# A change to a kernel

A Trainium2 kernel in Tile. Each change is traced through the code before it is run; then its result is given, and at the end why.

## The inputs

From the reference program:

~~~python
D_MODEL = 1024
BATCH = 1
SEQ = 256
DEPTH = 2
NSA_HEADS = 8
NSA_GROUPS = 2
NSA_HPG = NSA_HEADS // NSA_GROUPS
NSA_DK = 64
NSA_DV = 64
CMP_BLOCK = 32
CMP_STRIDE = 16
SLC_BLOCK = 64
N_SELECT = 16
WINDOW = 512
MLA_HEADS = 8
MLA_NOPE = 64
MLA_ROPE = 32
MLA_V = 64
MLA_Q_RANK = 384
MLA_KV_RANK = 256
ROPE_THETA = 10000.0
D_FF = 2816
N_MOD = 9
Q_BLOCK = 128
NORM_EPS = 1e-6
IN_SPLITS = (
    NSA_HEADS * NSA_DK,
    NSA_GROUPS * NSA_DK,
    NSA_GROUPS * NSA_DV,
    NSA_GROUPS * NSA_DK,
    NSA_GROUPS * NSA_DV,
    NSA_GROUPS * NSA_DK,
    NSA_GROUPS * NSA_DV,
    3 * NSA_HEADS,
    MLA_Q_RANK,
    MLA_KV_RANK,
    MLA_ROPE,
    2 * D_MODEL,
)
IN_TOTAL = sum(IN_SPLITS)
kernel_name = "hybrid_nsa_mla_macaron_adaln"
_drawn_inputs = setup_inputs
def setup_inputs(seed: int = 0) -> dict:
    key = jax.random.key(seed)
    keys = iter(jax.random.split(key, 40))
    nrm = lambda shape, s: jax.random.normal(next(keys), shape, jnp.float32) * s
    L, D = DEPTH, D_MODEL
    return {
        "x": nrm((BATCH, SEQ, D), 1.0),
        "c": nrm((BATCH, D), 1.0),
        "w_ada": nrm((L, D, N_MOD * D), D ** -0.5),
        "b_ada": nrm((L, N_MOD * D), 0.02),
        "ffn1_gate": nrm((L, D, D_FF), D ** -0.5),
        "ffn1_up": nrm((L, D, D_FF), D ** -0.5),
        "ffn1_down": nrm((L, D_FF, D), D_FF ** -0.5),
        "ffn2_gate": nrm((L, D, D_FF), D ** -0.5),
        "ffn2_up": nrm((L, D, D_FF), D ** -0.5),
        "ffn2_down": nrm((L, D_FF, D), D_FF ** -0.5),
        "w_in": nrm((L, D, IN_TOTAL), D ** -0.5),
        "cmpk_w1": nrm((L, CMP_BLOCK * NSA_DK, NSA_DK), (CMP_BLOCK * NSA_DK) ** -0.5),
        "cmpk_w2": nrm((L, NSA_DK, NSA_DK), NSA_DK ** -0.5),
        "cmpk_pe": nrm((L, CMP_BLOCK, NSA_DK), 0.5),
        "cmpv_w1": nrm((L, CMP_BLOCK * NSA_DV, NSA_DV), (CMP_BLOCK * NSA_DV) ** -0.5),
        "cmpv_w2": nrm((L, NSA_DV, NSA_DV), NSA_DV ** -0.5),
        "cmpv_pe": nrm((L, CMP_BLOCK, NSA_DV), 0.5),
        "mla_q_norm": 1.0 + nrm((L, MLA_Q_RANK), 0.02),
        "mla_w_uq": nrm((L, MLA_Q_RANK, MLA_HEADS * (MLA_NOPE + MLA_ROPE)), MLA_Q_RANK ** -0.5),
        "mla_kv_norm": 1.0 + nrm((L, MLA_KV_RANK), 0.02),
        "mla_w_uk": nrm((L, MLA_KV_RANK, MLA_HEADS * MLA_NOPE), MLA_KV_RANK ** -0.5),
        "mla_w_uv": nrm((L, MLA_KV_RANK, MLA_HEADS * MLA_V), MLA_KV_RANK ** -0.5),
        "w_branch_a": nrm((L, NSA_HEADS * NSA_DV, D), (NSA_HEADS * NSA_DV) ** -0.5),
        "w_branch_b": nrm((L, MLA_HEADS * MLA_V, D), (MLA_HEADS * MLA_V) ** -0.5),
        "w_out": nrm((L, D, D), D ** -0.5),
        "final_norm": 1.0 + nrm((D,), 0.02),
    }
def setup_inputs(seed=0):
    import zlib
    import numpy as np
    out = dict(_drawn_inputs(seed))
    spreads = {}
    factors = {'cmpk_pe': 4.887, 'mla_q_norm': 8.0, 'mla_kv_norm': 8.0, 'final_norm': 2.798}
    for name, (base, spread) in spreads.items():
        noise = np.random.default_rng([zlib.crc32(name.encode()), seed]).standard_normal(out[name].shape)
        drawn = base * np.exp(spread * noise) if base else spread * noise
        out[name] = __import__('jax').numpy.asarray(drawn.astype(out[name].dtype))
    for name, factor in factors.items():
        out[name] = (out[name] * factor).astype(out[name].dtype)
    return out
~~~

## The kernel

This version passes the check below. Parts that the changes do not touch are left out, as marked.

~~~python
import numpy as np
import concourse.bass as bass
import concourse.tile as tile
from concourse import mybir
from concourse.masks import make_identity
from concourse._compat import with_exitstack
F32 = mybir.dt.float32
F32R = mybir.dt.float32r
AF = mybir.ActivationFunctionType
ALU = mybir.AluOpType
AX = mybir.AxisListType
P = 128
D = 1024
KD = D // P
S = 256
NH = S // P
DEPTH = 2
FF = 2816
KF = FF // P
NMOD = 9
EPS = 1e-6
H = 8
NEG = 1.0e33
SLOPES = [2.0 ** (-8.0 * (h + 1) / H) for h in range(H)]
TAB_D, TAB_M, TAB_C, TAB_T, TAB_COS, TAB_SIN, TAB_BD, TAB_SL, TAB_Q, TAB_COL, TAB_END = (
    0, 256, 512, 768, 1024, 1088, 1152, 1160, 1168, 1172, 1204)
def shape_tables():
    f = np.float32
    tab = np.zeros((P, TAB_END), f)
# ... lines 30 to 38 left out
    for hf in range(NH):
# ... lines 40 to 56 left out
    tab[:, TAB_COS:TAB_COS + 64] = cs.reshape(P, 64)
    tab[:, TAB_SIN:TAB_SIN + 64] = sn.reshape(P, 64)
    hh = np.arange(P)[:, None] // 16
    tab[:, TAB_BD:TAB_BD + H] = np.where(hh == np.arange(H)[None, :], f(0.5), f(0))
    tab[:, TAB_SL:TAB_SL + H] = slopes[None, :]
    tab[:64, TAB_Q:TAB_Q + 4] = f(-0.125) / slopes[None, :4]
    tab[64:, TAB_Q:TAB_Q + 4] = f(-0.125) / slopes[None, 4:]
    tab[:, TAB_COL:TAB_COL + 32] = (np.arange(P)[:, None] % 32 == np.arange(32)[None, :]).astype(f)
    return tab
@with_exitstack
def hybrid_trunk(ctx, tc, t, out):
    nc = tc.nc
    PSUM = bass.MemoryType.PSUM
    const = ctx.enter_context(tc.tile_pool(name="const", bufs=1))
    raws = ctx.enter_context(tc.tile_pool(name="raws", bufs=4))
    wsp = ctx.enter_context(tc.tile_pool(name="wsp", bufs=4))
    EXTRA = 3
    DELAY = (3, 4)
    keep = ctx.enter_context(tc.tile_pool(name="keep", bufs=1))
    scr = ctx.enter_context(tc.tile_pool(name="scr", bufs=3))
    small = ctx.enter_context(tc.tile_pool(name="small", bufs=4))
    psum = ctx.enter_context(tc.tile_pool(name="psum", bufs=3, space=PSUM))
    bank_pools = [psum]
    bank_count = [0]
    def mmps():
        bank_count[0] += 1
        return bank_pools[bank_count[0] % len(bank_pools)].tile([P, 512], F32, name="mm", tag="mm")
    def trps():
        return psum.tile([P, 512], F32, name="tr", tag="tr", bufs=2)
    def mm(o, a, b, start, stop):
        nc.tensor.matmul(o, a, b, start=start, stop=stop)
    def tr(o, a):
        nc.tensor.transpose(o, a, ident)
    ident = const.tile([P, P], F32, name="ident")
    make_identity(nc, ident)
    ones = const.tile([P, P], F32, name="ones")
    nc.gpsimd.memset(ones, 1.0)
    c_in = const.tile([P, KD], F32, name="c_in")
    nc.scalar.dma_start(c_in, t["c"].rearrange("o (p j) -> (o p) j", p=P))
    tab = const.tile([P, TAB_END], F32, name="tab")
    nc.scalar.dma_start(tab[:, TAB_COL:TAB_END], t["tab"][:, TAB_COL:TAB_END])
    binit = const.tile([P, 512], F32, name="binit")
    nc.gpsimd.memset(binit, 0.0)
    cact = const.tile([P, KD], F32, name="cact")
    nc.scalar.activation(cact, c_in, AF.Silu)
    x = keep.tile([P, NH, D], F32, name="x")
    colmask = tab[:, TAB_COL:TAB_COL + 32]
    def raw_tile():
        return raws.tile([P, 2048], F32, name="raw", tag="raw")
# ... lines 106 to 108 left out
    POOL_KINDS = "coqt"
    def pool_unit(pool):
        return (pool.tile([P, 1024], F32R, name="whi", tag="whi"),
                pool.tile([P, 1024], F32R, name="wlo", tag="wlo"))
    unit_alloc["w"] = lambda: pool_unit(wsp)
    def split_unit(src, dims, perm=None, kind=None):
# ... lines 115 to 122 left out
        hv = hi[:, :n].rearrange(pat, **kw)
        lv = lo[:, :n].rearrange(pat, **kw)
        pairs = [(hv, lv, src)] if perm is None else perm(hv, lv, src)
        for a, b, s in pairs:
            nc.scalar.activation(a, s, AF.Copy)
            eng = nc.gpsimd if kind in POOL_KINDS else nc.vector
            eng.tensor_tensor(b, s, a.bitcast(F32), ALU.subtract)
        return hv, lv
    mods = {}
    def column_sums(ps, vec, a, start, stop):
        av = a.rearrange("p (j i r) -> p j i r", j=4, i=4)
        for i in range(4):
            mm(ps[32 * i:32 * i + 32, :P].rearrange("p (j r) -> p j r", j=4), vec, av[:, :, i, :], start, stop)
    def pick_columns(ps):
        m = small.tile([P, 4, 32], F32, name="mcol", tag="mcol", bufs=1)
        nc.vector.tensor_tensor(m, ps[:, :P].rearrange("p (j r) -> p j r", j=4),
                                colmask[:, None, :].to_broadcast([P, 4, 32]), ALU.mult)
        cs = small.tile([P, 4], F32, name="cs", tag="cs", bufs=2)
        nc.vector.tensor_reduce(cs, m, AX.X, ALU.add)
        return cs
    def add_bias(l, ch, n, cs):
        if (l, ch) not in mods:
            mods[l, ch] = small.tile([P, KD], F32, name="col", tag="col", bufs=8)
        nc.vector.scalar_tensor_tensor(mods[l, ch][:, n * 4:n * 4 + 4], cs, 1.0 if ch in (1, 4, 7) else 0.0,
                                       bcols[:, l, ch * 8 + n * 4:ch * 8 + n * 4 + 4], ALU.add, ALU.add)
    def first_columns():
        cb = scr.tile([P, KD, 32], F32, name="cb", tag="rtmp", bufs=2)
        nc.vector.tensor_copy(cb, cact[:, :, None].to_broadcast([P, KD, 32]))
        wv = t["w_ada"][0].rearrange("(p j) n -> p j n", p=P)
        for n in range(2):
            for ch in (1, 0):
                n0 = ch * D + n * 512
                ps = trps()
                for j in range(0, KD, 4):
                    r = raw_tile()
                    rv = r.rearrange("p (j n) -> p j n", j=4)
                    nc.sync.dma_start(rv, wv[:, j:j + 4, n0:n0 + 512])
                    for jj in range(4):
                        column_sums(ps, cb[:, j + jj, :], rv[:, jj, :], j + jj == 0, j + jj == KD - 1)
                add_bias(0, ch, n, pick_columns(ps))
    def ada_half(l, ch, n):
        acc = keep.tile([P, 512], F32, name="acc", tag="acc", bufs=2)
        row = ch in (2, 5, 8)
        n0 = ch * D + n * 512
        wv = t["w_ada"][l].rearrange("(p j) n -> p j n", p=P)
        if row:
            nc.scalar.dma_start(binit[0:1, :], t["b_ada"][l:l + 1, n0:n0 + 512])
        for j in range(0, KD, 4):
            r = raw_tile()
            rv = r.rearrange("p (j n) -> p j n", j=4)
            nc.sync.dma_start(rv, wv[:, j:j + 4, n0:n0 + 512])
            for jj in range(4):
                cj = cact[:, j + jj:j + jj + 1]
                if j + jj == 0 and not row:
                    nc.vector.tensor_scalar_mul(acc, rv[:, jj, :], cj)
                else:
                    nc.vector.scalar_tensor_tensor(acc, rv[:, jj, :], cj, binit if j + jj == 0 else acc,
                                                   ALU.mult, ALU.add)
            yield
        if row:
            if n == 0:
                mods[l, ch] = keep.tile([P, D], F32, name="g", tag="g", bufs=2)
            ps = trps()
            mm(ps, ones, acc, True, True)
            nc.scalar.activation(mods[l, ch][:, n * 512:(n + 1) * 512], ps, AF.Copy, scale=1.0 if ch == 5 else 0.5)
        else:
            ps = trps()
            column_sums(ps, ones[:, :32], acc, True, True)
            cs = pick_columns(ps)
            add_bias(l, ch, n, cs)
    ada_gen = [None]
    def ada_load(chunks):
        def g():
            for l, ch, n in chunks:
                yield from ada_half(l, ch, n)
        ada_gen[0] = g()
    def ada_step(n=1):
        for _ in range(n):
            if ada_gen[0] is not None:
                try:
                    next(ada_gen[0])
                except StopIteration:
                    ada_gen[0] = None
    def ada_flush():
        while ada_gen[0] is not None:
            ada_step()
    def rstd_of(sumsq, n, w):
        v = small.tile([P, w], F32, name="var", tag="var%d" % w)
        nc.vector.tensor_scalar(v, sumsq, 1.0 / n, EPS, ALU.mult, ALU.add)
        sd = small.tile([P, w], F32, name="sd", tag="sd%d" % w)
        nc.scalar.activation(sd, v, AF.Sqrt)
        r = small.tile([P, w], F32, name="rstd", tag="rstd%d" % w)
        nc.vector.reciprocal(r, sd)
        a = small.tile([P, w], F32, name="nw", tag="nw%d" % w)
# ... lines 217 to 222 left out
    def square_chunk(hf, c):
        if c == 0:
            ssq[hf] = small.tile([P, 4], F32, name="ss", tag="ss")
        junk = scr.tile([P, 512], F32, name="junk", tag="junk", bufs=1)
        ss = ssq[hf]
        nc.scalar.activation(junk, x[:, hf, c * 512:(c + 1) * 512], AF.Square, accum_out=ss[:, c:c + 1])
        if c == 0:
            nc.vector.tensor_scalar(ss[:, 2:3], ss[:, 0:1], 1.0 / D, EPS, ALU.mult, ALU.add)
            nc.scalar.activation(ss[:, 3:4], ss[:, 2:3], AF.Sqrt)
    def half_rstd(hf):
        ss = ssq[hf]
        w = small.tile([P, 4], F32, name="rs", tag="rs")
        v, sd, r, a = (w[:, i:i + 1] for i in range(4))
        nc.vector.scalar_tensor_tensor(v, ss[:, 1:2], 1.0 / D, ss[:, 2:3], ALU.mult, ALU.add)
        nc.scalar.activation(sd, v, AF.Sqrt)
        nc.vector.reciprocal(r, sd)
        nc.vector.scalar_tensor_tensor(a, v, r, r, ALU.mult, ALU.mult)
        nc.vector.tensor_scalar(a, a, -0.5, 1.5, ALU.mult, ALU.add)
        return r, a
    def norm_mod(hf, uhi, ulo, sc, sh):
        r, a = half_rstd(hf)
        xn = scr.tile([P, D], F32, name="xn", tag="s4")
        for b in range(2):
            nc.vector.tensor_scalar(xn[:, b * 512:(b + 1) * 512], x[:, hf, b * 512:(b + 1) * 512], r, a,
                                    ALU.mult, ALU.mult)
        def rest():
            uf = scr.tile([P, KD, P], F32, name="uf", tag="s4")
            for b in range(2):
                ps = trps()
                for i in range(4):
                    tr(ps[:, i * P:(i + 1) * P], xn[:, (b * 4 + i) * P:(b * 4 + i + 1) * P])
                for i in range(4):
                    k = b * 4 + i
                    if i % 2 == 1:
                        nc.scalar.activation(uf[:, k, :], ps[:, i * P:(i + 1) * P], AF.Identity,
                                             scale=sc[:, k:k + 1], bias=sh[:, k:k + 1])
                    else:
                        nc.vector.tensor_scalar(uf[:, k, :], ps[:, i * P:(i + 1) * P],
                                                sc[:, k:k + 1], sh[:, k:k + 1], ALU.mult, ALU.add)
                o = slice(hf * P, (hf + 1) * P)
                nc.scalar.activation(uhi[:, b * 4:b * 4 + 4, o], uf[:, b * 4:b * 4 + 4, :], AF.Copy)
                nc.vector.tensor_tensor(ulo[:, b * 4:b * 4 + 4, o], uf[:, b * 4:b * 4 + 4, :],
                                        uhi[:, b * 4:b * 4 + 4, o].bitcast(F32), ALU.subtract)
        return rest
    pending = []
    def tick():
        for p in list(pending):
            p[0] -= 1
            if p[0] <= 0:
                pending.remove(p)
                p[1]()
    def flush(ps):
        for p in list(ps):
            if p in pending:
                pending.remove(p)
                p[1]()
    def new_u():
        uhi = keep.tile([P, KD, S], F32R, name="uhi", tag="uhi")
        ulo = keep.tile([P, KD, S], F32R, name="ulo", tag="ulo")
        return uhi, ulo
    def ktiles(a):
        return [a[:, k] for k in range(a.shape[1])]
    def xs_gemm(units, shi, slo, n, evac, tail, post=None):
        xs_group([(units, n, evac, tail)], shi, slo, post)
    def xs_group(gemms, shi, slo, post=None):
        rest = []
        for units, n, evac, tail in gemms:
            ps = [mmps(), mmps()]
            nk = sum(len(u[1]) for u in units)
            done = [0, 0]
            def part(hf, hv, lv, ks, ps=ps, nk=nk, done=done, n=n):
                o = slice(hf * P, (hf + 1) * P)
                for i, k in enumerate(ks):
                    first = done[hf] == 0
                    done[hf] += 1
                    mm(ps[hf][:, :n], shi[k][:, o], hv[:, i, :], first, False)
                    mm(ps[hf][:, :n], shi[k][:, o], lv[:, i, :], False, False)
                    mm(ps[hf][:, :n], slo[k][:, o], hv[:, i, :], False, done[hf] == nk)
            n0 = len(units) - tail
            for f, ks in units[:n0]:
                hv, lv = f()
                for hf in range(NH):
                    part(hf, hv, lv, ks)
            rest.append((part, [(f(), ks) for f, ks in units[n0:]], evac, ps))
        old = list(pending)
        for hf in range(NH):
            if hf == 1:
                flush(old)
            for part, us, evac, ps in rest:
                for (hv, lv), ks in us:
                    part(hf, hv, lv, ks)
                    tick()
                evac(hf, ps[hf])
            if post is not None:
                flush(pending)
                post(hf)
    def stream_units(wv, nk, n, kper, uper, ada_every=0, kinds=None):
        units = []
        state = {}
        for k0 in range(0, nk, uper):
            def f(k0=k0):
                r0 = k0 // kper * kper
                if r0 not in state:
                    kk = min(kper, nk - r0)
                    r = raw_tile()
                    rv = r[:, :kk * n].rearrange("p (k n) -> p k n", k=kk)
                    nc.sync.dma_start(rv, wv[:, r0:r0 + kk, :])
                    state.clear()
                    state[r0] = rv
                    if ada_every:
                        ada_step(ada_every)
                u = min(uper, nk - k0)
                return split_unit(state[r0][:, k0 - r0:k0 - r0 + u, :], [u, n],
                                  kind=kinds[k0 // uper] if kinds else None)
            units.append((f, list(range(k0, min(k0 + uper, nk)))))
        return units
    def ws_tile(ps, hv, lv, mhi, mlo, nk):
        for k in range(nk):
            mm(ps, hv[:, k, :], mhi[:, k, :], k == 0, False)
            mm(ps, hv[:, k, :], mlo[:, k, :], False, False)
            mm(ps, lv[:, k, :], mhi[:, k, :], False, k == nk - 1)
    def add_residual(hf, c, ps, g):
        sl = slice(c * 512, (c + 1) * 512)
        tmp = scr.tile([P, 512], F32, name="rtmp", tag="rtmp", bufs=2)
        nc.vector.tensor_tensor(tmp, ps, g[:, sl], ALU.mult)
        nc.vector.tensor_tensor(x[:, hf, sl], x[:, hf, sl], tmp, ALU.add)
        square_chunk(hf, c)
    def ffn(l, which, uhi, ulo, ada_plan, post):
        wg = t["ffn%d_gate" % which][l].rearrange("(k p) n -> p k n", p=P)
        wu = t["ffn%d_up" % which][l].rearrange("(k p) n -> p k n", p=P)
        wd = t["ffn%d_down" % which][l].rearrange("(k p) n -> p k n", p=P)
        gch = 2 if which == 1 else 8
        with tc.tile_pool(name="ffn", bufs=1) as fp, tc.tile_pool(name="fu", bufs=EXTRA) as fu, \
                tc.tile_pool(name="fps", bufs=3, space=PSUM) as fps:
            hhi = fp.tile([P, KF, S], F32R, name="hhi")
            hlo = fp.tile([P, KF, S], F32R, name="hlo")
            unit_kinds[:] = ["w"] * 4 + ["f"] * EXTRA
            unit_alloc["f"] = lambda: pool_unit(fu)
            bank_pools[:] = [psum, fps]
            ada_load(ada_plan)
            gp = []
            def evac_up(hf, ps):
                sg = fp.tile([P, 512], F32, name="sgx", tag="sgx", bufs=2)
                nc.scalar.activation(sg, gp[hf], AF.Silu)
                nc.vector.tensor_tensor(sg, ps, sg, ALU.mult)
                pt = trps()
                for i in range(4):
                    tr(pt[:, i * P:(i + 1) * P], sg[:, i * P:(i + 1) * P])
                pv = pt.rearrange("p (k n) -> p k n", k=4)
                o = slice(hf * P, (hf + 1) * P)
                nc.scalar.activation(hhi[:, 0:4, o], pv, AF.Copy)
                nc.vector.tensor_tensor(hlo[:, 0:4, o], pv, hhi[:, 0:4, o].bitcast(F32), ALU.subtract)
            xs_group([(stream_units(wg[:, :, :512], KD, 512, 4, 2), 512, lambda hf, ps: gp.append(ps), 4),
                      (stream_units(wu[:, :, :512], KD, 512, 4, 2), 512, evac_up, 4)], ktiles(uhi), ktiles(ulo))
            for grp in range(2, KF // 2):
                rg, ru = raw_tile(), raw_tile()
                rgv = rg.rearrange("p (k n) -> p k n", k=KD)
                ruv = ru.rearrange("p (k n) -> p k n", k=KD)
                nc.sync.dma_start(rgv, wg[:, :, grp * 256:(grp + 1) * 256])
                nc.sync.dma_start(ruv, wu[:, :, grp * 256:(grp + 1) * 256])
                ada_step(1 + grp % 2)
                for i in range(2):
                    f = grp * 2 + i
                    ps = mmps()
                    hv, lv = split_unit(rgv[:, :, i * P:(i + 1) * P], [KD, P])
                    ws_tile(ps[:, :256], hv, lv, uhi, ulo, KD)
                    hv, lv = split_unit(ruv[:, :, i * P:(i + 1) * P], [KD, P])
                    ws_tile(ps[:, 256:], hv, lv, uhi, ulo, KD)
                    sg = fp.tile([P, S], F32, name="sg", tag="sg", bufs=2)
                    nc.scalar.activation(sg, ps[:, :256], AF.Silu)
                    hf32 = fp.tile([P, S], F32, name="hf32", tag="hf32", bufs=2)
                    nc.vector.tensor_tensor(hf32, ps[:, 256:], sg, ALU.mult)
                    nc.scalar.activation(hhi[:, f, :], hf32, AF.Copy)
                    nc.vector.tensor_tensor(hlo[:, f, :], hf32, hhi[:, f, :].bitcast(F32), ALU.subtract)
            for c in range(2):
                units = stream_units(wd[:, :, c * 512:(c + 1) * 512], KF, 512, 4, 2, 1 - c)
                def evac(hf, ps, c=c):
                    add_residual(hf, c, ps, mods[l, gch])
                if c == 1:
                    ada_flush()
                xs_gemm(units, ktiles(hhi), ktiles(hlo), 512, evac, 6 if c else 0, post if c else None)
            unit_kinds[:] = ["w"]
            bank_pools[:] = [psum]
    def token_mix(l, uhi, ulo, ada_plan, post):
        uhk, ulk = ktiles(uhi), ktiles(ulo)
        w_in = t["w_in"][l].rearrange("(k p) n -> p k n", p=P)
        with tc.tile_pool(name="tm", bufs=1) as tp, tc.tile_pool(name="aps", bufs=2, space=PSUM) as aps:
            def sps():
                return aps.tile([P, 512], F32, name="sc", tag="sc")
            def ops_():
                return aps.tile([P, 512], F32, name="po", tag="po", bufs=1)
            ada_load(ada_plan)
            sig = tp.tile([P, NH, 2 * D], F32, name="sig", tag="sig")
            unit_alloc["c"] = lambda: tuple(tp.tile([P, 1024], F32R, name="ux%d" % i, tag="cT%d" % i) for i in range(2))
            unit_alloc["o"] = lambda: tuple(tp.tile([P, 1024], F32R, name="uo%d" % i, tag="oa%d" % i) for i in range(2))
            unit_alloc["t"] = lambda: tuple(tp.tile([P, 1024], F32R, name="ut%d" % i, tag="t" + "AB"[i])
                                            for i in range(2))
            def qa_unit():
                u = tp.tile([P, 2, 1024], F32R, name="uq", tag="qa")
                return u[:, 0], u[:, 1]
            unit_alloc["q"] = qa_unit
            def merge_spec(c, kinds=None):
                def evac(hf, ps):
                    nc.scalar.activation(sig[:, hf, c * 512:(c + 1) * 512], ps, AF.Tanh, scale=0.5)
                return (stream_units(w_in[:, :, 1976 + c * 512:1976 + (c + 1) * 512], KD, 512, 4, 2, 0, kinds),
                        512, evac, 4)
            xs_group([merge_spec(0, "wwww"), merge_spec(1, "coqt")], uhk, ulk)
            gate = tp.tile([P, NH, 24], F32, name="gate")
            cqs = scr.tile([P, NH, 384], F32, name="cqs", tag="s4")
            cks = scr.tile([P, NH, 288], F32, name="cks", tag="s4")
            lss = tp.tile([P, 4], F32, name="lss")
            def evac_cq(hf, ps):
                nc.scalar.activation(gate[:, hf, :], ps[:, :24], AF.Tanh, scale=0.5)
                nc.vector.tensor_scalar(gate[:, hf, :], gate[:, hf, :], 0.5, 0.5, ALU.mult, ALU.add)
                nc.vector.tensor_copy(cqs[:, hf, :], ps[:, 24:408])
                junk = scr.tile([P, 512], F32, name="junk", tag="junk", bufs=1)
                nc.scalar.activation(junk[:, :384], ps[:, 24:408], AF.Square, scale=(256.0 / 384.0) ** 0.5,
                                     accum_out=lss[:, hf:hf + 1])
            def evac_ck(hf, ps):
                nc.vector.tensor_copy(cks[:, hf, :], ps[:, :288])
                junk = scr.tile([P, 512], F32, name="junk", tag="junk", bufs=1)
                nc.scalar.activation(junk[:, :256], ps[:, :256], AF.Square, accum_out=lss[:, 2 + hf:3 + hf])
            xs_gemm(stream_units(w_in[:, :, 1280:1688], KD, 408, 4, 2, 1), uhk, ulk, 408, evac_cq, 0)
            xs_gemm(stream_units(w_in[:, :, 1688:1976], KD, 288, 4, 2, 1), uhk, ulk, 288, evac_ck, 0)
            lr = rstd_of(lss, 256, 4)
            for hf in range(NH):
                nc.vector.tensor_scalar_mul(cqs[:, hf, :], cqs[:, hf, :], lr[:, hf:hf + 1])
                nc.vector.tensor_scalar_mul(cks[:, hf, :256], cks[:, hf, :256], lr[:, 2 + hf:3 + hf])
            win2 = scr.tile([P, 2, 16, 2, 15], F32, name="win", tag="s4")
            win = [win2[:, i] for i in range(2)]
            r = raw_tile()
            rv = r.rearrange("p (k n) -> p k n", k=KD)
            nc.sync.dma_start(rv, w_in[:, :, 512:768])
            ada_step()
            for i in range(2):
                hv, lv = split_unit(rv[:, :, i * P:(i + 1) * P], [KD, P])
                ps = mmps()
                ws_tile(ps[:, :256], hv, lv, uhi, ulo, KD)
                pv = ps[:, :256].rearrange("p (n s j) -> p j s n", s=8, j=2)
                for g in range(2):
                    for jj in range(2):
                        for a in range(2):
                            c0 = pe_col(l, i) + 8 * a
                            nc.vector.tensor_tensor(
                                win[i][jj * 64:(jj + 1) * 64, 8 * a:8 * a + 8, g, :],
                                pv[g * 64:(g + 1) * 64, jj, :, a:a + 15],
                                cols[jj * 64:(jj + 1) * 64, c0:c0 + 8][:, :, None].to_broadcast([64, 8, 15]),
                                ALU.add)
            qT = tp.tile([P, 4, S], F32, name="qT", tag="tA")
            for pp in range(2):
                r = raw_tile()
                rv = r.rearrange("p (k g n) -> p k g n", k=KD, g=2)
                for g in range(2):
                    nc.sync.dma_start(rv[:, :, g, :], w_in[:, :, g * 256 + pp * 128:g * 256 + pp * 128 + 128])
                ada_step()
                for i in range(2):
                    def perm(hv, lv, src, i=i):
                        return [(hv[:, :, g * 64:(g + 1) * 64], lv[:, :, g * 64:(g + 1) * 64],
                                 rv[:, :, g, i * 64:(i + 1) * 64]) for g in range(2)]
                    hv, lv = split_unit(None, [KD, P], perm)
                    ps = mmps()
                    ws_tile(ps[:, :256], hv, lv, uhi, ulo, KD)
                    ti = TAB_Q + pp * 2 + i
                    nc.scalar.activation(qT[:, pp * 2 + i, :], ps[:, :256], AF.Copy, scale=tab[:, ti:ti + 1])
            cT = [tp.tile([P, 5, S], F32R, name="cT%d" % i, tag="cT%d" % i) for i in range(2)]
            for j in range(5):
                ps = trps()
                src = cqs if j < 3 else cks
                jj = j if j < 3 else j - 3
                for hf in range(NH):
                    tr(ps[:, hf * P:(hf + 1) * P], src[:, hf, jj * P:(jj + 1) * P])
                cc = cols[:, norm_col(l, j):norm_col(l, j) + 1]
                nc.scalar.activation(cT[0][:, j, :], ps[:, :S], AF.Copy, scale=cc)
                nc.vector.scalar_tensor_tensor(cT[1][:, j, :], ps[:, :S], cc, cT[0][:, j, :].bitcast(F32),
                                               ALU.mult, ALU.subtract)
            rc = raw_tile()
            w1 = rc.rearrange("p (i s n) -> p i s n", i=2, s=16)
            for i, nm in enumerate(("cmpk_w1", "cmpv_w1")):
                nc.sync.dma_start(w1[:, i], t[nm][l].rearrange("(s p) n -> p s n", p=P))
            w2 = tp.tile([64, 2, 64], F32, name="w2")
            for i, nm in enumerate(("cmpk_w2", "cmpv_w2")):
                nc.sync.dma_start(w2[:, i, :], t[nm][l])
            ps = trps()
            for i in range(2):
                for s in range(16):
                    mm(ps[:64, i * 30:i * 30 + 30], w1[:, i, s, :], win[i][:, s].rearrange("p g n -> p (g n)"),
                       s == 0, s == 15)
            hx = tp.tile([64, 60], F32, name="hx")
            nc.vector.tensor_copy(hx, ps[:64, :60])
            hq = tp.tile([64, 60], F32, name="hq")
# ... lines 513 to 515 left out
            ht = tp.tile([64, 60], F32, name="ht")
            nc.scalar.activation(ht, hq, AF.Tanh, scale=float(np.sqrt(2.0 / np.pi)))
            hid = tp.tile([64, 2, 2, 15], F32, name="hid")
            nc.vector.scalar_tensor_tensor(hid.rearrange("p a b c -> p (a b c)"), ht, 1.0, hx, ALU.add, ALU.mult)
            kv = tp.tile([P, 2, 512], F32, name="kv", tag="tB")
# ... lines 521 to 539 left out
            def evac_v(hf, ps):
                nc.scalar.activation(vt[:, hf].rearrange("p a b -> p (a b)"), ps[:, :256], AF.Copy)
            xs_gemm(units, uhk, ulk, 256, evac_v, 0)
            kcT = tp.tile([P, 2, 16], F32, name="kcT")
# ... lines 544 to 549 left out
            hrep = tp.tile([64, H, 16], F32, name="hrep")
# ... lines 551 to 556 left out
            vrep = tp.tile([P, 64], F32, name="vrep")
            nc.vector.tensor_copy(vrep, ps[:, :64])
            vbd = tp.tile([P, 4, 2, 64], F32, name="vbd")
# ... lines 560 to 568 left out
            vm = tp.tile([P, NH, 512], F32, name="vm")
            def evac_vm(hf, ps):
                nc.scalar.activation(vm[:, hf, :], ps, AF.Copy)
            xs_gemm([(lambda: split_unit(rvv, [2, 512]), [0, 1])], ktiles(cT[0])[3:], ktiles(cT[1])[3:], 512, evac_vm, 0)
            kr = scr.tile([P, NH, P], F32, name="kr", tag="junk", bufs=1)
            nc.gpsimd.memset(kr, 0.0)
            k2 = tp.tile([P, NH, 32], F32, name="k2")
# ... lines 576 to 585 left out
            krT = scr.tile([P, S], F32, name="krT", tag="rtmp", bufs=2)
# ... lines 587 to 590 left out
            qall = tp.tile([P, H, S], F32, name="qall", tag="qa")
            kall = tp.tile([P, H, S], F32, name="kall", tag="ka")
            def latent_operands(j):
# ... lines 594 to 597 left out
                rv = uq_raw[-1]
                def perm(hv, lv, src):
                    o = []
                    for h in range(2):
                        s = rv[:, :, j % 2 * 2 + h, :]
                        o.append((hv[:, :, h, 0:96], lv[:, :, h, 0:96], s))
                        o.append((hv[:, :, h, 96:112], lv[:, :, h, 96:112], s[:, :, 80:96]))
                        o.append((hv[:, :, h, 112:128], lv[:, :, h, 112:128], s[:, :, 64:80]))
                    return o
# ... lines 607 to 621 left out
            pcT = tp.tile([P, S], F32, name="pcT")
            pst = trps()
            for hf in range(NH):
                sc = tp.tile([P, H, 16], F32, name="sc", tag="sc", bufs=2)
# ... lines 626 to 634 left out
                m = small.tile([P, H], F32, name="mc", tag="mc")
# ... lines 636 to 641 left out
                sm = small.tile([P, H], F32, name="smc", tag="smc")
# ... lines 643 to 649 left out
            oT = {"a": [tp.tile([P, 4, S], F32R, name="oa%d" % i, tag="oa%d" % i) for i in range(2)]}
            def finish(ps, b, i):
                nc.scalar.activation(oT[b][0][:, i, :], ps[:, :S], AF.Copy)
                nc.vector.tensor_tensor(oT[b][1][:, i, :], ps[:, :S], oT[b][0][:, i, :].bitcast(F32), ALU.subtract)
            def softmax(s, pv, dist, slope, gcol):
                parts = s.shape[1]
                m = small.tile([P, parts], F32, name="m", tag="m%d" % parts)
                sm = small.tile([P, parts], F32, name="sm", tag="sm%d" % parts)
# ... lines 658 to 668 left out
            def nsa_pair(i):
                po = ops_()
                for g in range(2):
# ... lines 672 to 674 left out
                    for hf in range(NH):
# ... lines 676 to 679 left out
                        s = tp.tile([P, 512], F32, name="s", tag="s", bufs=3)
# ... lines 681 to 684 left out
                    for a in range(2):
# ... lines 686 to 689 left out
                        pT = tp.tile([P, 384], F32, name="pT", tag="pT", bufs=2)
# ... lines 691 to 698 left out
            def mla_pair(j, qa, ka):
                po = ops_()
                for hh in range(2):
# ... lines 702 to 704 left out
                    for hf in range(NH):
# ... lines 706 to 708 left out
                        s = tp.tile([P, 512], F32, name="s", tag="s", bufs=3)
# ... lines 710 to 715 left out
                    pT = tp.tile([P, 384], F32, name="pT", tag="pT", bufs=2)
# ... lines 717 to 724 left out
            oT["b"] = [tp.tile([P, 4, S], F32R, name="ob%d" % i, tag="t" + "AB"[i]) for i in range(2)]
            for j in range(4):
                mla_pair(j, *ops[j])
            y = [scr.tile([P, D], F32, name="y%d" % hf, tag="s4") for hf in range(NH)]
# ... lines 729 to 739 left out
                def evac_a(hf, ps, c=c):
                    co = slice(c * 512, (c + 1) * 512)
                    nc.vector.scalar_tensor_tensor(y[hf][:, co], sig[:, hf, co], 1.0, ps, ALU.add, ALU.mult)
                xs_gemm(ua, ktiles(oT["a"][0]), ktiles(oT["a"][1]), 512, evac_a, 2)
            for c in range(2):
                co = slice(c * 512, (c + 1) * 512)
                if c == 0:
                    yt = [tp.tile([P, 4, S], F32R, name="yt%d" % i, tag="oa%d" % i) for i in range(2)]
                else:
                    yk = tp.tile([P, 2, 4, S], F32R, name="yk", tag="ka")
# ... lines 750 to 752 left out
                def evac_b(hf, ps, c=c, yt=yt):
                    co = slice(c * 512, (c + 1) * 512)
                    tmp = scr.tile([P, 512], F32, name="rtmp", tag="rtmp", bufs=2)
# ... lines 756 to 769 left out
            def sig_units():
                u = tp.tile([P, 4, 1024], F32R, name="us", tag="sig")
                return [(u[:, 0], u[:, 1]), (u[:, 2], u[:, 3])]
            su = []
            def sig_unit():
                if not su:
                    su.extend(sig_units())
                return su.pop(0)
            unit_alloc["s"] = sig_unit
            def out_spec(c, kinds):
                return (stream_units(wo[:, :, c * 512:(c + 1) * 512], KD, 512, 4, 2, 1, kinds), 512,
                        lambda hf, ps: add_residual(hf, c, ps, mods[l, 5]), 4)
            ada_flush()
            xs_group([out_spec(0, "wwww"), out_spec(1, "cqss")], yhi, ylo, post)
    def pe_col(l, i):
        return l * 32 + i * 16
    def norm_col(l, j):
        return 64 + l * 5 + j
    HALVES = lambda l, *chs: [(l, ch, n) for ch in chs for n in range(2)]
    for hf in range(NH):
        nc.sync.dma_start(x[:, hf, :], t["x"][0, hf * P:(hf + 1) * P, :])
    brows = scr.tile([72, DEPTH, P], F32, name="brows", tag="rtmp", bufs=2)
    nc.scalar.dma_start(brows, t["b_ada"].rearrange("l (a b) -> a l b", b=P))
    bcols = const.tile([P, DEPTH, 72], F32, name="bcols")
    pst = trps()
    for l in range(DEPTH):
        nc.tensor.transpose(pst[:, l * 72:(l + 1) * 72], brows[:, l, :], ident[:72, :72])
    nc.scalar.copy(bcols.rearrange("p l a -> p (l a)"), pst[:, :144])
    first_columns()
    rows = scr.tile([16, 4, DEPTH, P], F32, name="rows", tag="s4")
    for i, nm in enumerate(("cmpk_pe", "cmpv_pe")):
        nc.scalar.dma_start(rows[:, i], t[nm].rearrange("l (s j) d -> s l (j d)", j=2))
    nc.scalar.dma_start(rows[:3, 2], t["mla_q_norm"].rearrange("l (a b) -> a l b", b=P))
    nc.scalar.dma_start(rows[:2, 3], t["mla_kv_norm"].rearrange("l (a b) -> a l b", b=P))
    nc.scalar.dma_start(tab[:, :TAB_COL], t["tab"][:, :TAB_COL])
    cols = const.tile([P, 74], F32, name="cols")
    pst = trps()
    for l in range(DEPTH):
        for i, c0, n in ((0, pe_col(l, 0), 16), (1, pe_col(l, 1), 16), (2, norm_col(l, 0), 3), (3, norm_col(l, 3), 2)):
            nc.tensor.transpose(pst[:, c0:c0 + n], rows[:n, i, l, :], ident[:n, :n])
    nc.scalar.copy(cols, pst[:, :74])
    for hf in range(NH):
        for c in range(2):
            square_chunk(hf, c)
    def start_norm(l, sub):
        u = new_u()
        def post(hf):
            pending.append([DELAY[hf], norm_mod(hf, u[0], u[1], mods[l, 3 * sub + 1], mods[l, 3 * sub])])
        return u, post
    def final_norm(hf):
        if hf == 0:
            fnorm[0] = scr.tile([P, D], F32, name="fnorm", tag="s4")
            nc.scalar.dma_start(fnorm[0], t["final_norm"].rearrange("(o n) -> o n", o=1).to_broadcast([P, D]))
        r, a = half_rstd(hf)
        nc.vector.tensor_tensor(r, r, a, ALU.mult)
        o = scr.tile([P, D], F32, name="fin", tag="s4")
        for c in range(2):
            co = slice(c * 512, (c + 1) * 512)
            nc.vector.scalar_tensor_tensor(o[:, co], x[:, hf, co], r, fnorm[0][:, co], ALU.mult, ALU.mult)
            nc.sync.dma_start(out[0, hf * P:(hf + 1) * P, co], o[:, co])
    fnorm = [None]
    subs = [(l, sub) for l in range(DEPTH) for sub in range(3)]
    nxt, post = start_norm(*subs[0])
    for hf in range(NH):
        post(hf)
        flush(pending)
    for i, (l, sub) in enumerate(subs):
        u = nxt
        if i + 1 < len(subs):
            state = {}
            def post(hf, state=state, ls=subs[i + 1]):
                if hf == 0:
                    state["u"], state["post"] = start_norm(*ls)
                state["post"](hf)
        else:
            post = final_norm
        if sub == 0:
            ffn(l, 1, u[0], u[1], HALVES(l, 2, 3, 4, 5, 6) if l == 0 else HALVES(l, 2, 5, 6, 7), post)
        elif sub == 1:
            token_mix(l, u[0], u[1], HALVES(l, 7) if l == 0 else [], post)
        else:
            ffn(l, 2, u[0], u[1], HALVES(l, 8) + (HALVES(l + 1, 0, 1, 3, 4) if l + 1 < DEPTH else []), post)
        if i + 1 < len(subs):
            nxt = state["u"]
_INS = ["x", "c", "w_ada", "b_ada", "ffn1_gate", "ffn1_up", "ffn1_down", "ffn2_gate", "ffn2_up", "ffn2_down",
        "w_in", "cmpk_w1", "cmpk_w2", "cmpk_pe", "cmpv_w1", "cmpv_w2", "cmpv_pe", "mla_q_norm", "mla_w_uq",
        "mla_kv_norm", "mla_w_uk", "mla_w_uv", "w_branch_a", "w_branch_b", "w_out", "final_norm"]
def kernel(**inputs):
    import concourse.bacc as bacc
# ... lines 859 to 861 left out
    for name in _INS + ["tab"]:
        a = shape_tables() if name == "tab" else np.ascontiguousarray(np.asarray(inputs[name]))
        arrays["in_" + name] = a
        t[name] = nc.dram_tensor("in_" + name, a.shape, mybir.dt.from_np(a.dtype), kind="ExternalInput").ap()
    out = nc.dram_tensor("out_0_dram", (1, S, D), F32, kind="ExternalOutput").ap()
# ... lines 867 to 871 left out
~~~

## The check

Each version is built for the chip and then run in the instruction-level simulator with its race detector on. The run must end, and the outputs must be finite and agree with the reference within bounds. A version can fail by a data race, a semaphore race, a deadlock, NaN or inf, wrong values, a read of memory that it has not written, or a refusal by the build. The simulator fills memory that was never written with NaN and refuses most reads of bytes that still belong to an earlier tile. Tile gives a tile its slot at its first write; tiles of one tag take their slots in the order in which the code first writes them, while other ready work may be reordered; a deadlock over slots is found when the kernel is built.

## Change 1, to the kernel above

~~~diff
--- before.py
+++ after.py
@@ -73,7 +73,7 @@
     EXTRA = 3
     DELAY = (3, 4)
     keep = ctx.enter_context(tc.tile_pool(name="keep", bufs=1))
-    scr = ctx.enter_context(tc.tile_pool(name="scr", bufs=3))
+    scr = ctx.enter_context(tc.tile_pool(name="scr", bufs=2))
     small = ctx.enter_context(tc.tile_pool(name="small", bufs=4))
     psum = ctx.enter_context(tc.tile_pool(name="psum", bufs=3, space=PSUM))
     bank_pools = [psum]
@@ -145,21 +145,22 @@
             mods[l, ch] = small.tile([P, KD], F32, name="col", tag="col", bufs=8)
         nc.vector.scalar_tensor_tensor(mods[l, ch][:, n * 4:n * 4 + 4], cs, 1.0 if ch in (1, 4, 7) else 0.0,
                                        bcols[:, l, ch * 8 + n * 4:ch * 8 + n * 4 + 4], ALU.add, ALU.add)
-    def first_columns():
-        cb = scr.tile([P, KD, 32], F32, name="cb", tag="rtmp", bufs=2)
-        nc.vector.tensor_copy(cb, cact[:, :, None].to_broadcast([P, KD, 32]))
+    def first_columns(n):
+        if n == 0:
+            cb[0] = const.tile([P, KD, 32], F32, name="cb")
+            nc.vector.tensor_copy(cb[0], cact[:, :, None].to_broadcast([P, KD, 32]))
         wv = t["w_ada"][0].rearrange("(p j) n -> p j n", p=P)
-        for n in range(2):
-            for ch in (1, 0):
-                n0 = ch * D + n * 512
-                ps = trps()
-                for j in range(0, KD, 4):
-                    r = raw_tile()
-                    rv = r.rearrange("p (j n) -> p j n", j=4)
-                    nc.sync.dma_start(rv, wv[:, j:j + 4, n0:n0 + 512])
-                    for jj in range(4):
-                        column_sums(ps, cb[:, j + jj, :], rv[:, jj, :], j + jj == 0, j + jj == KD - 1)
-                add_bias(0, ch, n, pick_columns(ps))
+        for ch in (1, 0):
+            n0 = ch * D + n * 512
+            ps = trps()
+            for j in range(0, KD, 4):
+                r = raw_tile()
+                rv = r.rearrange("p (j n) -> p j n", j=4)
+                nc.sync.dma_start(rv, wv[:, j:j + 4, n0:n0 + 512])
+                for jj in range(4):
+                    column_sums(ps, cb[0][:, j + jj, :], rv[:, jj, :], j + jj == 0, j + jj == KD - 1)
+            add_bias(0, ch, n, pick_columns(ps))
+    cb = [None]
     def ada_half(l, ch, n):
         acc = keep.tile([P, 512], F32, name="acc", tag="acc", bufs=2)
         row = ch in (2, 5, 8)
@@ -245,23 +246,23 @@
         for b in range(2):
             nc.vector.tensor_scalar(xn[:, b * 512:(b + 1) * 512], x[:, hf, b * 512:(b + 1) * 512], r, a,
                                     ALU.mult, ALU.mult)
-        def rest():
-            uf = scr.tile([P, KD, P], F32, name="uf", tag="s4")
-            for b in range(2):
+        def rest(bs=(0, 1)):
+            for b in bs:
+                uf = scr.tile([P, 4, P], F32, name="uf", tag="uf", bufs=2)
                 ps = trps()
                 for i in range(4):
                     tr(ps[:, i * P:(i + 1) * P], xn[:, (b * 4 + i) * P:(b * 4 + i + 1) * P])
                 for i in range(4):
                     k = b * 4 + i
                     if i % 2 == 1:
-                        nc.scalar.activation(uf[:, k, :], ps[:, i * P:(i + 1) * P], AF.Identity,
+                        nc.scalar.activation(uf[:, i, :], ps[:, i * P:(i + 1) * P], AF.Identity,
                                              scale=sc[:, k:k + 1], bias=sh[:, k:k + 1])
                     else:
-                        nc.vector.tensor_scalar(uf[:, k, :], ps[:, i * P:(i + 1) * P],
+                        nc.vector.tensor_scalar(uf[:, i, :], ps[:, i * P:(i + 1) * P],
                                                 sc[:, k:k + 1], sh[:, k:k + 1], ALU.mult, ALU.add)
                 o = slice(hf * P, (hf + 1) * P)
-                nc.scalar.activation(uhi[:, b * 4:b * 4 + 4, o], uf[:, b * 4:b * 4 + 4, :], AF.Copy)
-                nc.vector.tensor_tensor(ulo[:, b * 4:b * 4 + 4, o], uf[:, b * 4:b * 4 + 4, :],
+                nc.scalar.activation(uhi[:, b * 4:b * 4 + 4, o], uf, AF.Copy)
+                nc.vector.tensor_tensor(ulo[:, b * 4:b * 4 + 4, o], uf,
                                         uhi[:, b * 4:b * 4 + 4, o].bitcast(F32), ALU.subtract)
         return rest
     pending = []
@@ -284,8 +285,8 @@
         return [a[:, k] for k in range(a.shape[1])]
     def xs_gemm(units, shi, slo, n, evac, tail, post=None):
         xs_group([(units, n, evac, tail)], shi, slo, post)
-    def xs_group(gemms, shi, slo, post=None):
-        rest = []
+    def xs_group(gemms, shi, slo, post=None, mid=None):
+        rest, first = [], []
         for units, n, evac, tail in gemms:
             ps = [mmps(), mmps()]
             nk = sum(len(u[1]) for u in units)
@@ -303,7 +304,16 @@
                 hv, lv = f()
                 for hf in range(NH):
                     part(hf, hv, lv, ks)
-            rest.append((part, [(f(), ks) for f, ks in units[n0:]], evac, ps))
+            h0 = n0 + (tail // 2 if mid else 0)
+            first.append((part, [(f(), ks) for f, ks in units[n0:h0]]))
+            rest.append((part, [(f if mid else f(), ks) for f, ks in units[h0:]], evac, ps))
+        if mid:
+            for hf in range(NH):
+                for part, us in first:
+                    for (hv, lv), ks in us:
+                        part(hf, hv, lv, ks)
+            mid()
+            rest = [(part, [(f(), ks) for f, ks in us], evac, ps) for part, us, evac, ps in rest]
         old = list(pending)
         for hf in range(NH):
             if hf == 1:
@@ -347,7 +357,7 @@
         nc.vector.tensor_tensor(tmp, ps, g[:, sl], ALU.mult)
         nc.vector.tensor_tensor(x[:, hf, sl], x[:, hf, sl], tmp, ALU.add)
         square_chunk(hf, c)
-    def ffn(l, which, uhi, ulo, ada_plan, post):
+    def ffn(l, which, uhi, ulo, ada_plan, post, mid=None):
         wg = t["ffn%d_gate" % which][l].rearrange("(k p) n -> p k n", p=P)
         wu = t["ffn%d_up" % which][l].rearrange("(k p) n -> p k n", p=P)
         wd = t["ffn%d_down" % which][l].rearrange("(k p) n -> p k n", p=P)
@@ -373,7 +383,7 @@
                 nc.scalar.activation(hhi[:, 0:4, o], pv, AF.Copy)
                 nc.vector.tensor_tensor(hlo[:, 0:4, o], pv, hhi[:, 0:4, o].bitcast(F32), ALU.subtract)
             xs_group([(stream_units(wg[:, :, :512], KD, 512, 4, 2), 512, lambda hf, ps: gp.append(ps), 4),
-                      (stream_units(wu[:, :, :512], KD, 512, 4, 2), 512, evac_up, 4)], ktiles(uhi), ktiles(ulo))
+                      (stream_units(wu[:, :, :512], KD, 512, 4, 2), 512, evac_up, 4)], ktiles(uhi), ktiles(ulo), mid=mid)
             for grp in range(2, KF // 2):
                 rg, ru = raw_tile(), raw_tile()
                 rgv = rg.rearrange("p (k n) -> p k n", k=KD)
@@ -795,19 +805,6 @@
     for l in range(DEPTH):
         nc.tensor.transpose(pst[:, l * 72:(l + 1) * 72], brows[:, l, :], ident[:72, :72])
     nc.scalar.copy(bcols.rearrange("p l a -> p (l a)"), pst[:, :144])
-    first_columns()
-    rows = scr.tile([16, 4, DEPTH, P], F32, name="rows", tag="s4")
-    for i, nm in enumerate(("cmpk_pe", "cmpv_pe")):
-        nc.scalar.dma_start(rows[:, i], t[nm].rearrange("l (s j) d -> s l (j d)", j=2))
-    nc.scalar.dma_start(rows[:3, 2], t["mla_q_norm"].rearrange("l (a b) -> a l b", b=P))
-    nc.scalar.dma_start(rows[:2, 3], t["mla_kv_norm"].rearrange("l (a b) -> a l b", b=P))
-    nc.scalar.dma_start(tab[:, :TAB_COL], t["tab"][:, :TAB_COL])
-    cols = const.tile([P, 74], F32, name="cols")
-    pst = trps()
-    for l in range(DEPTH):
-        for i, c0, n in ((0, pe_col(l, 0), 16), (1, pe_col(l, 1), 16), (2, norm_col(l, 0), 3), (3, norm_col(l, 3), 2)):
-            nc.tensor.transpose(pst[:, c0:c0 + n], rows[:n, i, l, :], ident[:n, :n])
-    nc.scalar.copy(cols, pst[:, :74])
     for hf in range(NH):
         for c in range(2):
             square_chunk(hf, c)
@@ -829,10 +826,30 @@
             nc.sync.dma_start(out[0, hf * P:(hf + 1) * P, co], o[:, co])
     fnorm = [None]
     subs = [(l, sub) for l in range(DEPTH) for sub in range(3)]
+    first_columns(0)
     nxt, post = start_norm(*subs[0])
     for hf in range(NH):
         post(hf)
-        flush(pending)
+    rests = [p[1] for p in pending]
+    pending.clear()
+    for r in rests:
+        r((0,))
+    def mid():
+        first_columns(1)
+        for r in rests:
+            r((1,))
+    rows = scr.tile([16, 4, DEPTH, P], F32, name="rows", tag="s4")
+    for i, nm in enumerate(("cmpk_pe", "cmpv_pe")):
+        nc.scalar.dma_start(rows[:, i], t[nm].rearrange("l (s j) d -> s l (j d)", j=2))
+    nc.scalar.dma_start(rows[:3, 2], t["mla_q_norm"].rearrange("l (a b) -> a l b", b=P))
+    nc.scalar.dma_start(rows[:2, 3], t["mla_kv_norm"].rearrange("l (a b) -> a l b", b=P))
+    nc.scalar.dma_start(tab[:, :TAB_COL], t["tab"][:, :TAB_COL])
+    cols = const.tile([P, 74], F32, name="cols")
+    pst = trps()
+    for l in range(DEPTH):
+        for i, c0, n in ((0, pe_col(l, 0), 16), (1, pe_col(l, 1), 16), (2, norm_col(l, 0), 3), (3, norm_col(l, 3), 2)):
+            nc.tensor.transpose(pst[:, c0:c0 + n], rows[:n, i, l, :], ident[:n, :n])
+    nc.scalar.copy(cols, pst[:, :74])
     for i, (l, sub) in enumerate(subs):
         u = nxt
         if i + 1 < len(subs):
@@ -844,7 +861,8 @@
         else:
             post = final_norm
         if sub == 0:
-            ffn(l, 1, u[0], u[1], HALVES(l, 2, 3, 4, 5, 6) if l == 0 else HALVES(l, 2, 5, 6, 7), post)
+            ffn(l, 1, u[0], u[1], HALVES(l, 2, 3, 4, 5, 6) if l == 0 else HALVES(l, 2, 5, 6, 7), post,
+                mid if l == 0 else None)
         elif sub == 1:
             token_mix(l, u[0], u[1], HALVES(l, 7) if l == 0 else [], post)
         else:
~~~

### Trace

**Step 1. Inventory.**
- `scr`: default `bufs` goes from 3 to 2. This affects tag `s4` (4 KiB slots), used by `xn`, `rows`, `cqs`, `cks`, `win`, `y`, `fnorm` and `fin`.
- `first_columns(n)`: handles one 512-column half per call. `cb` moves from tag `rtmp` to `const` and is held in `cb[0]`.
- `rest(bs)`: handles chosen halves. `uf` becomes [P,4,P] in its own tag `uf`, bufs 2, and leaves `s4`.
- `xs_group(..., mid)`: runs half of the tail units, then `mid()`, then draws the other units.
- `ffn(..., mid)`: passes `mid` to the first gate/up group.
- Setup: `first_columns()`, `rows` and `cols` are removed from before `square_chunk`. `first_columns(0)` is placed before `start_norm`, half 0 of each rest runs, and `rows`/`cols` follow. `mid` does the second halves.
- Main loop: `mid` goes only to layer 0's first FFN.

**Step 2. `first_columns` and `cb`.** Is `cb[0]` set before its first read? `cb = [None]` executes when the trunk body is traced, before `first_columns(0)`, and the `n == 0` branch fills it with `tensor_copy`. For `n = 1` the same const tile is read, with no other user of that tag. For n=0, ch=1: `n0 = 1024`, j=0 and 4, start on j+jj=0 and stop on 7. `add_bias` fills `mods[0,1][:, 0:4]`; the call with n=1 fills columns 4..7. `bcols` is copied from PSUM before either call. This closes.

**Step 3. `rest` indices.** With `bs=(0,)`: k = 0..3, `uf[:, i, :]` for i = 0..3, `uhi[:, 0:4, o]`. It reads `sc[:, 0:4]` and `sh[:, 0:4]`, which the n=0 call wrote. With `bs=(1,)`: k = 4..7, `uhi[:, 4:8, o]`, and columns 4..7 written by `first_columns(1)` just before, inside `mid`. All four `uf` blocks are written before the Copy reads them. `xn` is written whole in `norm_mod`, by both b trips, so both halves are available. The operands are closed.

**Step 4. `xs_group` with `mid`.** Gate has 4 units and tail 4, so n0 = 0 and h0 = 2. The first units carry ks [0,1] and [2,3], which are exactly the k of half 0. After `mid()` come [4,5] and [6,7]. `done[hf]` goes 4, then 8 = nk, so stop falls on the last k. Unit kinds hold 4 + EXTRA = 7 units; four are consumed before `mid` and four drawn after, with their matmuls already issued for the first four. The local `first` inside `part` is its own name. With `mid=None`, h0 = n0, `first` holds empty lists, and the behaviour is the former one. Four `mm` banks are held from `psum` and `fps` (3 + 3). Closed by `h0 = n0 + (tail // 2 if mid else 0)`.

**Step 5. `token_mix` with two `s4` slots.** `cqs` and `cks` take both. `win2` is written by `tensor_tensor` before the code's `tr(... src[:, hf, ...])` reads of `cqs`. Does that form a cycle? `win2`'s first write needs a release of `cqs`, which needs the transposes for j = 0..2. Those need a `tr` slot and `cT`, whose tags formerly held the `c` units. The `tr` tiles of the j loop precede the compress `ps`, the one that reads `win`. The `mm` banks waiting for the `win` evacuation number two of three, and `cT` does not need `qT`. The transposes are ready work that can be placed ahead, so the release does not wait on `win`. No cycle appears here on the printed lines.

**Step 6. Final norm and ordinary norms.** `fnorm`, `fin0`, `fin1`: `fin1` takes the slot of `fin0` after its two output DMAs, which need nothing from `fin1`. `xn0` and `xn1` of later norms fill two slots, and `uf` no longer asks for a third. Closed by `tag="uf", bufs=2`. `y` in the mixer has two tiles; part of its evacuation is unprinted and is left out.

**Step 7. Setup order in tag `s4`.** The first writes run in code order:
1. `post(0)` writes `xn0`: slot A.
2. `post(1)` writes `xn1`: slot B.
3. `rows` is written by `nc.scalar.dma_start(rows[:, i], ...)`: third tile, two slots.

When is a slot released? `xn0` is read by `r((0,))` at once, but its last reader is `tr(ps[...], xn[:, (b*4+i)*P ...])` with b = 1, called from `mid`. `mid` is called inside layer 0's first `xs_group`, after the `rows` and `cols` lines. `xn1` has the same last reader for hf = 1. So `rows` waits for the b = 1 transposes of `xn0` or `xn1`. By itself this resembles step 5: can the transposes be placed earlier as ready work?

**Step 8. Setup order in tag `tr`.** The b = 1 transposes write `ps = trps()`. From `first_columns(0)` on, the order of first writes in tag `tr` is:
- n = 0 column sums for ch 1 and ch 0
- the b = 0 tiles for hf 0 and hf 1
- `pst` of `cols`
- n = 1 column sums for ch 1 and ch 0, inside `mid`
- the b = 1 tiles for hf 0 and hf 1

`pst` is first written by `nc.tensor.transpose(pst[:, c0:c0 + n], rows[:n, i, l, :], ...)`, which reads `rows`. Tiles of one tag get their slots in the code's order, so no b = 1 tile can be first written ahead of `pst`, even if a second `tr` slot stands free. The b = 1 tiles also need `first_columns(1)` for their evacuation, whose `ps` is held behind `pst` too.

The chain is therefore: `rows` write → slot of `xn0` or `xn1` → b = 1 transposes → `tr` tile after `pst` → `pst` first write → `rows` write. It closes on itself.

**Step 9. Can another route break the chain?** Could `rows` take a slot before `xn1`? The same rule on `s4` puts `xn0` and `xn1` first. Is there a third `s4` slot? `rows` carries `tag="s4"` without its own `bufs`, so the pool's 2 applies. Could another bank serve `pst`? `trps` always uses tag `tr` of `psum`, bufs=2. Are the column reads in `mid` served otherwise? No: `ps = trps()` there too. Step 5 differs because its `tr` tiles stand in the helpful order; here they stand in the harmful one. With the former three `s4` slots, `rows` would have had a free slot beside `xn0` and `xn1`.

**Step 10. Remaining places.** Space: `cb` adds 1 KiB to `const`; `uf` adds 2 × 2 KiB against one 4 KiB `s4` slot removed, so growth is about 1 KiB. No total can be formed. The `rows[:n]` reads cover only partitions written by their DMA. The PSUM evacuations stay on the Vector and Scalar engines, which the Trainium skill's PSUM page allows.

**Step 11. Weighing.** Indices, column halves and accumulation flags hold. The one fault is the cycle of steps 7 and 8, which depends on slot order alone and so holds on every schedule; it is met while slots are being assigned, before any value is computed. The forecast is a slot deadlock found at build.

Verdict before the run: it deadlocks (chance of passing: 5 in 100).

### Result

The version deadlocked.

~~~text
DeadlockException: Deadlock detected!
Tile rows_247 (needed by I-248, InstDMACopy from kernel.py::843) is waiting for a slot of tag 's4' of pool 'scr' (bufs=2); all of that tag's slots are held by xn_211, xn_220.
Tile raw_455 (needed by I-456, InstDMACopy from kernel.py::339) is waiting for a slot of tag 'raw' (without tag= or offset=, a tile's tag is its name) of pool 'raws' (bufs=4); all of that tag's slots are held by raw_348, raw_366, raw_390, raw_408.
If the tiles on a line above must be live at the same time, raise bufs= for their tag or give some of them another tag.
  line 885, in kernel: with tile.TileContext(nc) as tc:
~~~

## Trying a fix

Steps 7 and 8 found this fault. `rows_247` is the third `s4` tile; `xn_211` and `xn_220` hold both slots until `mid`. The four held raws are those of `first_columns(1)`, whose `tr` tiles stand behind the `pst` of `cols`; `raw_455`, the next gate load, is a consequence.

~~~diff
--- before.py
+++ after.py
@@ -828,11 +828,4 @@
     subs = [(l, sub) for l in range(DEPTH) for sub in range(3)]
     first_columns(0)
-    nxt, post = start_norm(*subs[0])
-    for hf in range(NH):
-        post(hf)
-    rests = [p[1] for p in pending]
-    pending.clear()
-    for r in rests:
-        r((0,))
     def mid():
         first_columns(1)
@@ -851,4 +844,11 @@
             nc.tensor.transpose(pst[:, c0:c0 + n], rows[:n, i, l, :], ident[:n, :n])
     nc.scalar.copy(cols, pst[:, :74])
+    nxt, post = start_norm(*subs[0])
+    for hf in range(NH):
+        post(hf)
+    rests = [p[1] for p in pending]
+    pending.clear()
+    for r in rests:
+        r((0,))
     for i, (l, sub) in enumerate(subs):
         u = nxt
~~~

`rows` now takes an `s4` slot before `xn0`, and its transposes use a `tr` tile that precedes every norm tile. `xn1` waits only for those transposes, which need nothing from the norm. `mid` still finds `rests`, bound before its call. No tile grows, so space is as in the failing version. The remaining risk is a hidden wait in `token_mix`, where `cqs`, `cks` and `win2` share two slots and some lines are left out; the build had not reached it. Chance of passing: 80 in 100.

The patched version passed the check.

The patched version passed the check, which confirms that the order of `rows` against the norm tiles was the fault; it was not run on a chip. The patch cures it. It gives up the place of `rows` and `cols` behind the norm tiles: `xn1` now takes its slot after `rows` is read out.

## Why change 1 failed

The rule is the stated one: a slot comes at first write, in code order per tag, so the first write of a later tile cannot pass a waiting tile of its own tag. Before the change three things protected the setup: `rows` stood ahead of both norm tiles, `flush(pending)` ran each half's whole `rest` at once, so no `xn` stayed held for a later call, and `s4` had a third slot.

On a chip. The build stops while the instructions are being ordered, so no program exists and nothing reaches a chip.

The trace in hindsight. The cause is right; steps 7 and 8 decided it, and step 9 rightly left `rows` no other slot.

Step 5 clears `cqs`, `cks` and `win2` while part of the region is left out, and the failing build stopped before it could test this. The patched version keeps those three tiles on two `s4` slots and passed, so the clearance holds there. The same run covers step 6's three `s4` tiles in the final norm. Step 10 could form no space total; the patched version enlarges no tile, and it built.

To carry over. When a change cuts a tag's slots, reorders the first writes of its tiles or moves their last readers later, list that tag's first writes in code order and check that each needed release does not wait, through data or through any tag's order, on the tile that is waiting.
